# A change to a kernel

A Trainium2 kernel in Tile. Each change is traced through the code before it is run; then its result is given, and at the end why.

## The inputs

From the reference program:

~~~python
D_MODEL = 1024
BATCH = 1
SEQ = 256
DEPTH = 1
MEM_LEN = 256
HEAD_DIM = 64
MIX_WIDTH = D_MODEL
DA_WIDTH = MIX_WIDTH // 2
SB_WIDTH = MIX_WIDTH - DA_WIDTH
DA_HEADS = DA_WIDTH // (2 * HEAD_DIM)
DA_V = 2 * HEAD_DIM
SB_HEADS = SB_WIDTH // HEAD_DIM
DA_Q_COLS = DA_HEADS * 2 * HEAD_DIM
DA_K_COLS = DA_HEADS * 2 * HEAD_DIM
DA_V_COLS = DA_HEADS * DA_V
SB_COLS = SB_HEADS * HEAD_DIM
IN_COLS = DA_Q_COLS + DA_K_COLS + DA_V_COLS + 3 * SB_COLS
ROT_DIM = HEAD_DIM // 4
ROPE_THETA = 500000.0
X_HEADS = 4
X_HEAD_DIM = D_MODEL // X_HEADS
D_FF = 4 * D_MODEL
Q_BLOCK = 128
EPS = 1e-6
ROPE_THETA_2 = 10000.0
NORM_EPS = 1e-6
NEG = -1e30
NSA_HEADS = 12
NSA_KV_GROUPS = 3
NSA_HPG = NSA_HEADS // NSA_KV_GROUPS
CMP_BLOCK = 32
CMP_STRIDE = 16
CMP_HIDDEN = 256
SLC_BLOCK = 64
SLC_TOPK = 16
WIN_SIZE = 512
SLC_Q_BLOCK = 64
WIN_Q_BLOCK = 128
DIL_PAIRS = ((128, 1), (512, 4), (2048, 16))
DIL_GROUPS = len(DIL_PAIRS)
DIL_HPG = 4
DIL_HEADS = DIL_GROUPS * DIL_HPG
def setup_inputs(seed=0):
    out = dict(first_inputs(seed))
    for name, value in second_inputs(seed + 1).items():
        if name != "x":
            out[name + "_2"] = value
    return out
def setup_inputs(seed=0):
    import zlib
    import numpy as np
    out = dict(_drawn_inputs(seed))
    spreads = {}
    factors = {'lambda_k1': 3.127,
     'lambda_q2': 3.306,
     'g_subln': 4.834,
     'g_cross': 8.0,
     'g_mem': 8.0,
     'g_mlp': 3.211,
     'norm1_g_2': 7.557,
     'q_norm_a_2': 8.0,
     'k_norm_cmp_2': 8.0,
     'k_norm_slc_2': 8.0,
     'k_norm_win_2': 8.0,
     'cmp_k_pos_2': 5.913,
     'q_norm_b_2': 8.0,
     'k_norm_b_2': 8.0,
     'norm2_g_2': 8.825,
     'cmp_v_pos_2': 6.064}
    for name, (base, spread) in spreads.items():
        noise = np.random.default_rng([zlib.crc32(name.encode()), seed]).standard_normal(out[name].shape)
        drawn = base * np.exp(spread * noise) if base else spread * noise
        out[name] = __import__('jax').numpy.asarray(drawn.astype(out[name].dtype))
    for name, factor in factors.items():
        out[name] = (out[name] * factor).astype(out[name].dtype)
    return out
~~~

## The kernel

This version passes the check below. Parts that the changes do not touch are left out, as marked.

~~~python
import math
from contextlib import ExitStack
import numpy as np
import concourse.bass as bass
import concourse.tile as tile
from concourse import mybir
F32 = mybir.dt.float32
F32R = mybir.dt.float32r
I32 = mybir.dt.int32
AF = mybir.ActivationFunctionType
ALU = mybir.AluOpType
AX = mybir.AxisListType
PSUM = bass.MemoryType.PSUM
P = 128
T = 256
NT = 2
D = 1024
KC = 8
HD = 64
# ... lines 20 to 26 left out
NSA_H = 12
NSA_G = 3
# ... lines 29 to 35 left out
def shape_constants():
# ... lines 37 to 42 left out
    for w, d in DIL:
        parts = []
        for qo, ko in ((P, P), (P, 0)):
            diff = (q + qo) - (k + ko)
            ok = (diff >= 0) & (diff <= w) & (diff % d == 0)
            parts.append(np.where(ok, 0.0, BIG).astype(np.float32))
        rows.append(np.concatenate(parts, 1))
    c["masks"] = np.stack(rows, 1)
# ... lines 51 to 54 left out
    c["cmpmask"] = np.stack([np.where(okc, 0.0, BIG), np.where(okc, 1.0, 0.0)], 1).astype(np.float32)
# ... lines 56 to 64 left out
    c["ropec"] = np.tile(cs(cc), (NSA_G, 1, 1))
    c["inv1"] = np.power(np.float32(500000.0), -np.arange(0, 16, 2, dtype=np.float32) / np.float32(16)).astype(
        np.float32)[None, :]
    c["headsel"] = (np.arange(64)[:, None] // 16 == np.arange(4)[None, :]).astype(np.float32)
    return c
def two_pi_pieces():
    rest, out = 2 * math.pi, []
    for _ in range(4):
        e = math.floor(math.log2(rest)) - 6
        p = math.floor(rest / 2.0 ** e) * 2.0 ** e
        out.append(p)
# ... lines 76 to 82 stand in the diff
    def __init__(self, *gens):
        self.gens, self.debt = list(gens), 0.0
    def fill(self, us):
        self.debt += us
        while self.debt > 0 and self.gens:
            try:
                self.debt -= next(self.gens[0])
            except StopIteration:
                self.gens.pop(0)
        if not self.gens:
            self.debt = 0.0
    def flush(self):
        self.fill(1e9)
# ... lines 96 to 98 left out
class Builder:
    def __init__(self, ctx, tc, I, O):
        self.tc, self.nc, self.I, self.O = tc, tc.nc, I, O
# ... lines 102 to 105 left out
        self.ps = tp("psum", 1, space=PSUM)
# ... lines 107 to 120 left out
    def t(self, shape, tag, bufs=None, dt=F32, pool=None):
        self.n += 1
        name = f"{tag}_{self.n}"
        if bufs is None:
            n = int(np.prod(shape[1:]))
            _, tag, bufs = next(c for c in self.CLASSES if c[0] >= n)
        return (pool or self.sp).tile(list(shape), dt, name=name, tag=tag, bufs=bufs)
    def G(self, shape=(P, 512)):
        return self.t(shape, "G", 3, pool=self.ps)
    def Z(self, shape=(P, 512)):
        return self.t(shape, "Z", 2, pool=self.ps)
    def X(self, shape=(P, 512)):
        return self.t(shape, "X", 2, pool=self.ps)
    def Oo(self, shape=(P, 512)):
        return self.t(shape, "O", 1, pool=self.ps)
    def const(self, name, shape, dt=F32, src=None, temp=None):
        t = self.t(shape, temp, self.NP if temp == "p" else None) if temp else self.cp.tile(
# ... lines 138 to 140 left out
    NRAW, NPART, NP = 2, 9, 10
    def wunit(self, src, j, n, dmas=1):
        nc = self.nc
        raw = self.t([P, j, n], "wraw", self.NRAW, pool=self.wp)
        for i in range(dmas):
            js = slice(i * j // dmas, (i + 1) * j // dmas)
# ... lines 147 to 149 left out
        for j0 in range(0, j, rows):
            for c0 in range(0, n, cols):
# ... lines 152 to 154 left out
                nc.scalar.activation(hi, r, AF.Copy)
# ... lines 156 to 161 left out
    def wcols_ahead(self, w, c0):
# ... lines 163 to 167 left out
        for j in range(0, KC, 2):
            self.split1(hi[:, j:j + 2], lo[:, j:j + 2], raw[:, j:j + 2])
# ... lines 170 to 174 left out
    def mm3(self, out, w, x, first, last):
        mm = self.nc.tensor.matmul
        mm(out, w[0], x[0], start=first, stop=False, skip_group_check=True)
        mm(out, w[0], x[1], start=False, stop=False, skip_group_check=True)
        mm(out, w[1], x[0], start=False, stop=last, skip_group_check=True)
# ... lines 180 to 185 left out
    def split(self, hi, lo, chunk, gain, ks):
        for k in ks:
            self.split1(hi[:, k], lo[:, k], chunk(k), None if gain is None else gain[:, k:k + 1])
    def split1(self, hi, lo, c, g=None, scale=None):
        nc = self.nc
        if g is None and scale is None:
            nc.scalar.activation(hi, c, AF.Copy)
            nc.vector.tensor_tensor(out=lo, in0=c, in1=hi, op=ALU.subtract)
        else:
            s = g if g is not None else scale
            nc.scalar.activation(hi, c, AF.Copy, scale=s)
            nc.vector.scalar_tensor_tensor(out=lo, in0=c, scalar=s, in1=hi, op0=ALU.mult, op1=ALU.subtract)
# ... lines 198 to 207 left out
    def gemm_n(self, u, x, n, outs, where=None):
# ... lines 209 to 214 left out
        mm = self.nc.tensor.matmul
        for k in range(KC):
            w = u(k)
            for tt in range(NT):
                ts_ = slice(tt * P, (tt + 1) * P)
                first = k == 0 and (tt == 0 or 2 * n > 512)
                mm(outs[tt], x[0][:, k, ts_], w[0], start=first, stop=False, skip_group_check=True)
                mm(outs[tt], x[0][:, k, ts_], w[1], start=False, stop=False, skip_group_check=True)
                mm(outs[tt], x[1][:, k, ts_], w[0], start=False, stop=(k == KC - 1), skip_group_check=True)
            yield 0.00256 * n
    def acc_new(self):
        return [self.Z((P, 2, T)), self.X((P, 2, T)), self.Z((P, 2, T)), self.X((P, 2, T))]
    def acc_add(self, acc, w, j, x, first, last, ms=range(KC)):
        for m in ms:
            self.mm3(acc[m // 2][:, m % 2], w(j, m * P, m * P + P), x, first=(first and m % 2 == 0), last=last)
    def sumsq(self, x, gain2=None, square=None, whole=False):
        nc = self.nc
        acc = self.t([P, T], "ss")
        acc2 = None if gain2 is None else self.t([P, 2, T], "ss2")
        for k in range(0, KC, 2):
            s = self.t([P, 2, T], "sq2")
            if gain2 is not None:
# ... lines 237 to 239 left out
                if k:
                    nc.vector.tensor_tensor(out=acc2, in0=acc2, in1=s2, op=ALU.add)
# ... lines 242 to 245 left out
            if k == 0:
                nc.gpsimd.tensor_tensor(out=acc, in0=s[:, 0], in1=s[:, 1], op=ALU.add)
            elif k < KC - 2 or whole:
                for j in range(2):
                    nc.gpsimd.tensor_tensor(out=acc, in0=acc, in1=s[:, j], op=ALU.add)
        accs = [acc] if whole else [acc, s[:, 0], s[:, 1]]
        return accs if gain2 is None else (accs, [acc2[:, 0], acc2[:, 1]])
    def rsqrt(self, out, in_, scale):
# ... lines 254 to 256 left out
        nc.vector.tensor_scalar(out=v, in0=in_, scalar1=scale, scalar2=EPS, op0=ALU.mult, op1=ALU.add)
# ... lines 258 to 261 left out
        nc.vector.scalar_tensor_tensor(out=out, in0=v, scalar=1.5, in1=y, op0=ALU.add, op1=ALU.mult)
    def rstd_n(self, accs, n, tag):
        ps = self.Oo()
        for i, parts in enumerate(accs):
            for tt in range(NT):
                for j, a in enumerate(parts):
# ... lines 268 to 281 left out
    def row(self, r, tag):
        ps = self.Oo()
# ... lines 284 to 289 left out
        self.nc.scalar.activation(out, ps[:, :T], AF.Copy)
        return out
    def rstd_t(self, acc, n, tag):
        ps = self.Oo()
# ... lines 294 to 297 left out
    def transpose(self, out, in_):
        n = in_.shape[0]
        self.nc.tensor.transpose(out, in_, self.ident[:n, :n])
    def setup(self):
        nc, I = self.nc, self.I
# ... lines 303 to 311 left out
        self.g = {n: gains[:, 8 * i:8 * i + 8] for i, n in enumerate(GAINS)}
# ... lines 313 to 315 left out
        self.one = self.cp.tile([P, 1], F32, name="one")
# ... lines 317 to 323 left out
    def setup2(self):
        self.tri = self.const("tri", [P, P])
        self.masks = self.const("masks", [P, 4, 256])
        self.rope1()
        self.lam()
    def rope1(self):
        nc = self.nc
        pos = self.const("pos", [P, NT], I32)
        inv = self.const("inv1", [P, 8], src=self.I["inv1"].to_broadcast([P, 8]))
# ... lines 333 to 339 left out
        nc.vector.tensor_scalar(out=n, in0=ang, scalar1=1.0 / (2 * math.pi), scalar2=magic, op0=ALU.mult, op1=ALU.add)
        nc.vector.tensor_scalar(out=n, in0=n, scalar1=-magic, scalar2=None, op0=ALU.add)
        for p in two_pi_pieces():
            nc.vector.scalar_tensor_tensor(out=ang, in0=n, scalar=-p, in1=ang, op0=ALU.mult, op1=ALU.add)
# ... lines 344 to 348 left out
        self.with_tables("trig_and_small", nc.scalar.activation(pin, ang, AF.Copy), [lambda: nc.scalar.activation(self.sin1, ang, AF.Sin),
                                                lambda: nc.scalar.activation(n, ang, AF.Sin, scale=0.5)])
        nc.vector.tensor_tensor(out=n, in0=n, in1=n, op=ALU.mult)
        nc.vector.tensor_scalar(out=self.cos1, in0=n, scalar1=-2.0, scalar2=1.0, op0=ALU.mult, op1=ALU.add)
    def lam(self):
        nc = self.nc
        v = self.const("lambdas", [P, 4, HD], src=self.I["lambdas"].to_broadcast([P, 4, HD]), temp="lv")
# ... lines 356 to 359 left out
        nc.vector.tensor_reduce(out=s, in_=p, axis=AX.X, op=ALU.add)
        nc.scalar.activation(s, s, AF.Exp)
        nc.vector.tensor_tensor(out=self.lamb, in0=s[:, 0:1], in1=s[:, 1:2], op=ALU.subtract)
        nc.vector.tensor_scalar(out=self.lamb, in0=self.lamb, scalar1=LAM_INIT, scalar2=None, op0=ALU.add)
    def sb_project(self, act, half, rr, res):
# ... lines 365 to 369 left out
        rb = r[:, None, :].to_broadcast([P, 2, T])
# ... lines 371 to 375 left out
        for tt in range(NT):
            nc.scalar.activation(v[:, tt], o[tt], AF.Copy, scale=rn[:, tt:tt + 1])
        res += [q, k, v]
    def sb_heads(self, q, k, v, ys, F):
        nc, mm = self.nc, self.nc.tensor.matmul
        heads = [(c, a, slice(64 * a, 64 * a + 64)) for c in range(2) for a in range(2)]
        e = self.t([P, 4, 384], "sbe")
        zs = []
        for i, (c, a, rs) in enumerate(heads):
            z = (self.Z, self.X)[i % 2]()
            zs.append(z)
            mm(z[:, 0:256], k[rs, c, 0:P], q[rs, c], start=True, stop=True)
            mm(z[:, 256:384], k[rs, c, P:T], q[rs, c, P:T], start=False, stop=True, skip_group_check=True)
            nc.scalar.activation(e[:, i], z[:, :384], AF.Abs)
        F.fill(3)
        x = nc.scalar.activation(e, e, AF.Exp, scale=-1.0)
        self.with_tables("natural_log", x, [lambda: nc.scalar.activation(e, e, AF.Ln, bias=self.one)])
        F.fill(3)
        ps = []
        for i, z in enumerate(zs):
            s = self.t([P, 384], "p", self.NP)
            nc.vector.scalar_tensor_tensor(out=s, in0=z[:, :384], scalar=0.0, in1=e[:, i], op0=ALU.max, op1=ALU.add)
            for c0 in (0, 256):
                self.strict(s[:, c0:c0 + P])
            F.fill(0.7)
            mm(z[:, 0:256], self.tri, s[:, 0:256], start=False, stop=True, skip_group_check=True)
            mm(z[:, 128:256], self.nones, s[:, 256:384], start=False, stop=True, skip_group_check=True)
            mm(z[:, 256:384], self.tri, s[:, 256:384], start=False, stop=True, skip_group_check=True)
            p = self.t([P, 384], "p", self.NP)
            ps.append(p)
# ... lines 406 to 408 left out
        F.fill(1.5)
        for c in range(2):
            po = self.Oo((P, T))
            for i in (2 * c, 2 * c + 1):
                rs = heads[i][2]
                vs = slice(i * HD, (i + 1) * HD)
                mm(po[rs, P:T], v[:, 1, vs], ps[i][:, 256:384], start=True, stop=False, skip_group_check=True)
                mm(po[rs], v[:, 0, vs], ps[i][:, 0:256], start=False, stop=True, skip_group_check=True)
            self.split1(ys[c][0], ys[c][1], po)
            F.fill(1)
    def strict(self, x):
        self.nc.gpsimd.affine_select(out=x, in_=x, pattern=[[1, P]], compare_op=ALU.is_gt, fill=0.0, base=0,
                                     channel_multiplier=-1)
    def da_project(self, act, rn, res):
# ... lines 423 to 425 left out
        for u in (0, 2, 1, 3):
            o = []
            yield from self.gemm_n(self.wcols(w, 256 * u), act, 256, o)
            for tt in range(NT):
                nc.scalar.activation(qk[:, tt, 4 * u:4 * u + 4], o[tt], AF.Copy, scale=rn[:, tt:tt + 1])
        for u in range(2):
            o = []
            yield from self.gemm_n(self.wcols(w, 1024 + 256 * u), act, 256, o)
            for tt in range(NT):
                nc.scalar.activation(v[u][:, tt], o[tt], AF.Copy, scale=rn[:, tt:tt + 1])
            if u:
                continue
            for tt in range(NT):
                x = qk[:, tt]
                c = self.cos1[:, tt, None, :].to_broadcast([P, 16, 8])
                s = self.sin1[:, tt, None, :].to_broadcast([P, 16, 8])
# ... lines 442 to 447 left out
                nc.vector.tensor_tensor(out=x[:, :, 8:16], in0=a[:, 2], in1=a[:, 3], op=ALU.add)
# ... lines 449 to 460 left out
        ps = (where or self.X)()
# ... lines 462 to 465 left out
        ps = (where or self.X)()
# ... lines 467 to 469 left out
    def scores(self, q, k):
        mm = self.nc.tensor.matmul
        z = self.Z()
        mm(z[:, 0:256], q[:, P:T], k[:, 0:256], start=True, stop=True)
        mm(z[:, 256:384], q[:, 0:P], k[:, 128:256], start=True, stop=True)
        return z
    QS = (slice(0, 256), slice(256, 384))
    def masked_min(self, s, z1, z0, mask, m):
        for i, (z, mk) in enumerate(((z1, mask), (z0, mask[:, 0:P]))):
            self.nc.vector.tensor_tensor_reduce(out=s[:, self.QS[i]], in0=z, in1=mk, scale=1.0,
                                                scalar=3e38, op0=ALU.add, op1=ALU.min, accum_out=m[:, i:i + 1])
    def exps(self, s, m, sums):
        for i, sl in enumerate(self.QS):
            self.nc.scalar.activation(s[:, sl], s[:, sl], AF.Exp, scale=-1.0, bias=m[:, i:i + 1],
                                      accum_out=sums[:, i:i + 1])
    def scale_rows(self, p, f):
        a, b = self.QS
        self.nc.vector.tensor_scalar(out=p[:, a], in0=p[:, a], scalar1=f[:, 0:1], scalar2=None, op0=ALU.mult)
        self.nc.scalar.activation(p[:, b], p[:, b], AF.Copy, scale=f[:, 1:2])
    def probs_t(self, p):
        ps = self.X()
        self.transpose(ps[:, 0:P], p[:, 256:384])
        self.transpose(ps[:, P:T], p[:, P:T])
        self.transpose(ps[:, T:T + P], p[:, 0:P])
        pt = self.t([P, 384], "pt", 3)
        self.nc.scalar.activation(pt, ps[:, :384], AF.Copy)
        return pt
    def pv(self, po, v0, v1, pt, first, last):
        mm = self.nc.tensor.matmul
        mm(po[:, P:T], v1, pt[:, 256:384], start=first, stop=False, skip_group_check=True)
        mm(po, v0, pt[:, 0:256], start=False, stop=last, skip_group_check=True)
    def da_scores(self, q, k):
        nc = self.nc
        ps_, sums = [], self.t([P, 2, 2], "sum")
        for c in range(2):
            rs = slice(64 * c, 64 * c + 64)
# ... lines 506 to 512 left out
        nc.vector.reciprocal(out=r, in_=sums)
        nc.vector.tensor_scalar(out=r[:, 1], in0=r[:, 1], scalar1=self.lamb, scalar2=None, op0=ALU.mult)
        p0, p1 = ps_
        self.scale_rows(p1, r[:, 1])
        for i, sl in enumerate(self.QS):
# ... lines 518 to 520 left out
    def da_values(self, p, v0, v1, yh, yl, F):
        nc = self.nc
        pt = self.probs_t(p)
        F.fill(0.8)
        po = self.Oo((P, T))
        self.pv(po, v0, v1, pt, True, True)
        o = self.t([P, T], "dao")
        s = self.t([P, T], "sq")
        nc.scalar.activation(o, po, AF.Copy)
        nc.scalar.activation(s, po, AF.Square)
        F.fill(1)
        r = self.rstd_t(s, P, "dar")
        nc.vector.scalar_tensor_tensor(out=o, in0=o, scalar=self.gsub, in1=r, op0=ALU.mult, op1=ALU.mult)
        self.split1(yh, yl, o)
    def mem_project(self, mact, rr, mk, mv):
        nc, w = self.nc, self.I["w_xkv"]
        for u in range(4):
# ... lines 538 to 540 left out
            nc.vector.tensor_tensor(out=mk[:, 2 * u:2 * u + 2], in0=o[0], in1=mr[:, None, :].to_broadcast([P, 2, T]),
                                    op=ALU.mult)
        for u in range(4):
            o = []
            yield from self.gemm_n(self.wcols(w, D + 256 * u), mact, 256, o)
            for tt in range(NT):
                nc.scalar.activation(mv[:, tt, 256 * u:256 * u + 256], o[tt], AF.Copy, scale=mrn[:, tt:tt + 1])
    def rr(self, ss, tag):
        got = []
        def get():
            if not got:
                r = self.rstd_n([ss], D, tag + "n")
# ... lines 553 to 555 left out
    def mem_act(self):
# ... lines 557 to 560 left out
        ss = self.t([P, T], "ss")
        for k in range(0, KC, 2):
# ... lines 563 to 567 left out
            if k == 0:
                nc.gpsimd.tensor_tensor(out=ss, in0=s[:, 0], in1=s[:, 1], op=ALU.add)
            else:
                for j in range(2):
                    nc.gpsimd.tensor_tensor(out=ss, in0=ss, in1=s[:, j], op=ALU.add)
        return (hi, lo), [ss]
    def out_rows(self, wsrc, order, x, first, acc=None, evac=None):
        acc = acc or self.acc_new()
        for i, u in enumerate(order):
# ... lines 577 to 586 left out
    def block1(self):
        nc, I = self.nc, self.I
# ... lines 589 to 593 left out
        yc = lambda k: (y[0][:, k], y[1][:, k])
# ... lines 595 to 597 left out
        F = Filler(self.sb_project(act, 1, rr, sb[1]))
        self.sb_heads(*sb[0], [yc(4), yc(5)], F)
        F.flush()
        da = []
        F = Filler(self.da_project(act, rr()[1], da))
        self.sb_heads(*sb[1], [yc(6), yc(7)], F)
        mact, mss = self.mem_act()
        F.flush()
        mk = self.t([P, KC, T], "mk")
        mv = self.t([P, NT, D], "mv")
        F = Filler(self.mem_project(mact, self.rr(mss, "mrb"), mk, mv))
        qk, v = da
        qT, kT = self.da_transposed(qk)
        F.fill(1)
        ps_ = {}
        for h in range(DA_H + 1):
            if h < DA_H:
                ps_[h] = self.da_scores(qT[h], kT[h])
                F.fill(2.5)
            if h:
                g = h - 1
                vs = slice(g % 2 * P, (g % 2 + 1) * P)
                self.da_values(ps_.pop(g), v[g // 2][:, 0, vs], v[g // 2][:, 1, vs], *yc(g), F)
                F.fill(2.5)
        F.flush()
        h1 = self.t([P, KC, T], "h")
        def evac(mp, o):
            sl = slice(2 * mp, 2 * mp + 2)
            nc.vector.tensor_tensor(out=h1[:, sl], in0=o, in1=x[:, sl], op=ALU.add)
        self.out_rows(I["w_out"], (2, 3, 0, 1), yc, True, evac=evac)
        return self.cross(h1, mk, mv)
    def cross(self, h, mk, mv):
        nc, I = self.nc, self.I
# ... lines 631 to 638 left out
        def q_out(u):
            nc.vector.scalar_tensor_tensor(out=q[:, 2 * u:2 * u + 2], in0=outs[u], scalar=-1.0 / 16,
                                           in1=rr()[0][:, None, :].to_broadcast([P, 2, T]), op0=ALU.mult, op1=ALU.mult)
# ... lines 642 to 649 left out
        self.cross_values(p.pop(0), mv, 0, o)
# ... lines 651 to 653 left out
        self.cross_values(p.pop(1), mv, 1, o)
        p[3] = self.cross_scores(q, mk, 3)
        self.cross_values(p.pop(2), mv, 2, o)
        self.cross_values(p.pop(3), mv, 3, o)
        h2 = self.t([P, KC, T], "h")
        def evac(mp, a):
            sl = slice(2 * mp, 2 * mp + 2)
            nc.vector.tensor_tensor(out=h2[:, sl], in0=a, in1=h[:, sl], op=ALU.add)
        self.out_rows(I["w_xo"], range(4), oc, True, evac=evac)
        return h2
    def cross_scores(self, q, mk, h):
        nc, mm = self.nc, self.nc.tensor.matmul
        z = self.Z((P, 2, T))
        for tt in range(NT):
            for j in range(2):
                mm(z[:, tt], q[:, 2 * h + j, tt * P:(tt + 1) * P], mk[:, 2 * h + j], start=(j == 0), stop=(j == 1))
        m = self.t([P, 2], "mx")
        nc.vector.tensor_reduce(out=m, in_=z, axis=AX.X, op=ALU.min)
# ... lines 672 to 676 left out
        nc.vector.reciprocal(out=s, in_=s)
# ... lines 678 to 680 left out
    def cross_values(self, p, mv, h, o):
        nc, mm = self.nc, self.nc.tensor.matmul
        ps = self.X((P, 2, T))
        for kt in range(NT):
            for tt in range(NT):
                self.transpose(ps[:, kt, tt * P:(tt + 1) * P], p[:, tt, kt * P:(kt + 1) * P])
        pt = self.t([P, 2, T], "xpt")
        nc.scalar.activation(pt, ps, AF.Copy)
        po = self.Oo((P, 2, T))
        for j in range(2):
            for kt in range(NT):
                mm(po[:, j], mv[:, kt, (2 * h + j) * P:(2 * h + j + 1) * P], pt[:, kt], start=(kt == 0), stop=(kt == 1))
        self.split1(o[0][:, 2 * h:2 * h + 2], o[1][:, 2 * h:2 * h + 2], po)
    def mlp(self, h, gain, w_up, w_down, finish, aside=None):
# ... lines 695 to 697 left out
        ss, = self.sumsq(h, whole=True)
        a = {}
        def relu2(u, o):
# ... lines 701 to 707 left out
            self.split1(hi, lo, s)
# ... lines 709 to 716 left out
        for u in range(2, nu):
            run(self.gemm_t([self.wcols(w_up, 256 * u)], act, outs))
            relu2(u, outs[u])
            acc = self.out_rows(w_down, [u - 2], lambda k: a.pop(k), u == 2, acc)
            if aside:
                aside(u)
            if u == 2:
                r = self.rstd_t(ss, D, "rb")
# ... lines 725 to 727 left out
    def mlp_residual(self, h, out):
        nc = self.nc
        def finish(mp, acc, r2):
            sl = slice(2 * mp, 2 * mp + 2)
            t = self.t([P, 2, T], "mt", 2)
            nc.vector.tensor_tensor(out=t, in0=acc, in1=r2[:, None, :].to_broadcast([P, 2, T]), op=ALU.mult)
            nc.vector.tensor_tensor(out=out[:, sl], in0=t, in1=h[:, sl], op=ALU.add)
        return finish
    def before_block2(self, u):
# ... lines 737 to 741 left out
        if u == 13:
            self.ahead.append(self.wcols_ahead(w, 0))
    def setup_block2(self):
        nc, cp = self.nc, self.cp
        hg = self.const("headgains", [P, 6, HD], src=self.I["headgains"].to_broadcast([P, 6, HD]), temp="p")
        rope = self.const("rope2", [P, NT, 2, 32], temp="rope")
        self.ropec = self.const("ropec", [48, 2, 32])
        self.cmpmask = self.const("cmpmask", [P, 2, 2, 16])
# ... lines 750 to 755 left out
        for i in range(5):
# ... lines 757 to 759 left out
            self.rt.append(r)
# ... lines 761 to 764 left out
    def rope_table(self, out, g, cs):
        nc, n = self.nc, out.shape[0]
        two = lambda ap: ap.rearrange("p (a b) -> p a b", a=2)
        nc.vector.tensor_tensor(out=two(out[:, 0]), in0=two(g), in1=cs[:, 0, None, :].to_broadcast([n, 2, 32]),
# ... lines 769 to 772 left out
    def norm_rope(self, xs, tabs, outs, H):
# ... lines 774 to 778 left out
        ss = self.t([n, nt, H], "nss")
        rs = self.t([n, nt, H], "nrs")
        view = (lambda ap: ap) if len(dims) == 3 else (lambda ap: ap.rearrange("p (a h) d -> p a h d", a=dims[1]))
        v2 = (lambda ap: ap) if len(dims) == 3 else (lambda ap: ap.rearrange("p (a h) -> p a h", a=dims[1]))
        for tt, x in enumerate(xs):
            nc.scalar.activation(view(sq[:, tt].rearrange("p (h d) -> p h d", d=HD)), x, AF.Square)
        nc.vector.tensor_reduce(out=ss, in_=sq.rearrange("p t (h d) -> p t h d", d=HD), axis=AX.X, op=ALU.add)
        self.rsqrt(rs, ss, 1.0 / HD)
        for tt, x in enumerate(xs):
            xn = sq[:, tt].rearrange("p (h d) -> p h d", d=HD)
            r = v2(rs[:, tt])
            r = r[:, :, None].to_broadcast(dims) if len(dims) == 3 else r[:, :, :, None].to_broadcast(dims)
            nc.vector.tensor_tensor(out=view(xn), in0=x, in1=r, op=ALU.mult)
            b = self.t([n, H, HD], "nrb", 2)
            for i in range(2):
                o, f = slice(32 * i, 32 * i + 32), slice(32 - 32 * i, 64 - 32 * i)
                tab = tabs(tt, 1)
                tab = tab[:, None, o].to_broadcast([n, H, 32]) if len(tab.shape) == 2 else tab[:, :, o]
                nc.vector.tensor_tensor(out=b[:, :, o], in0=xn[:, :, f], in1=tab, op=ALU.mult)
            tab = tabs(tt, 0)
            tab = tab[:, None, :].to_broadcast([n, H, HD])
            nc.vector.tensor_tensor(out=xn, in0=xn, in1=tab, op=ALU.mult)
            nc.vector.tensor_tensor(out=outs[tt], in0=xn, in1=b, op=ALU.add)
    def blocks(self, kc2, v0, pos):
# ... lines 803 to 805 left out
        for g in range(3):
# ... lines 807 to 809 left out
            for j0, x in ((0, lo), (8, hi)):
                nc.vector.tensor_tensor(out=bk[:, j0:j0 + 8, g, 0:NCMP], in0=x,
                                        in1=pos[:, j0:j0 + 8, None].to_broadcast([P, 8, NCMP]), op=ALU.add)
        b2 = self.t([P, 16, 112], "bkh", dt=F32R)
        bv = bk.rearrange("p j g c -> p j (g c)")
        nc.vector.tensor_copy(b2[:, :, 48:64], self.zero.to_broadcast([P, 16, 16]))
        self.split1(b2[:, :, 0:48], b2[:, :, 64:112], bv)
        return b2
    def compress(self, b2, w1, res):
        nc = self.nc
        o = self.G()
        mm = nc.tensor.matmul
        for half in range(2):
            w = self.wunit(w1[half * 1024:(half + 1) * 1024, :].rearrange("(k p) n -> p k n", p=P), 8, 256)
            for k in range(8):
                kk = 8 * half + k
                wk = w(k)
                mm(o[0:112, 0:256], b2[:, kk], wk[0], start=(kk == 0), stop=False)
                mm(o[0:112, 0:256], b2[:, kk], wk[1], start=False, stop=(kk == 15))
# ... lines 829 to 831 left out
        nc.scalar.activation(t, o[64:112, 0:256], AF.Copy)
        nc.vector.tensor_tensor(out=x, in0=o[0:48, 0:256], in1=t, op=ALU.add)
        nc.scalar.activation(t, x, AF.Square)
        nc.vector.tensor_scalar(out=t, in0=t, scalar1=0.044715, scalar2=1.0, op0=ALU.mult, op1=ALU.add)
        nc.vector.tensor_tensor(out=t, in0=t, in1=x, op=ALU.mult)
        nc.vector.tensor_scalar(out=t, in0=t, scalar1=-50.0, scalar2=None, op0=ALU.max)
        ps = self.X()
# ... lines 839 to 844 left out
        nc.vector.tensor_scalar(out=e, in0=e, scalar1=1.0, scalar2=None, op0=ALU.add)
        nc.vector.reciprocal(out=e, in_=e)
        nc.vector.tensor_tensor(out=g.rearrange("p m c -> p (m c)"), in0=ps[:, 96:192], in1=e, op=ALU.mult)
        res.append(g)
    def nsa_project(self, act, rr, res, q0):
# ... lines 850 to 852 left out
        yield from self.gemm_t([self.ahead[0]], act, o, where=self.Z)
        yield from self.gemm_t([self.wcols(w, 1024, 128)], act, o, 1, self.Z)
        rb, rrn = rr()
        outs = [o[0][:, 0], o[0][:, 1], o[1][:, 0]]
        for i, o in enumerate(outs):
            for a in range(2):
                rs = slice(64 * a, 64 * a + 64)
                nc.vector.tensor_tensor(out=kc2[0:64, 2 * i + a], in0=o[rs], in1=rb[rs], op=ALU.mult)
                nc.vector.tensor_tensor(out=kc2[64:128, 2 * i + a, 0:255], in0=o[rs, 1:256], in1=rb[rs, 1:256],
# ... lines 862 to 864 left out
        kv = self.t([P, NT, 804], "kv")
        res += [kc2, kv]
        for u in range(3):
            o = []
            yield from self.gemm_n(self.wcols(w, 1152 + 268 * u, 268), act, 268, o, self.X if u == 1 else None)
            for tt in range(NT):
                nc.scalar.activation(kv[:, tt, 268 * u:268 * u + 268], o[tt], AF.Copy, scale=rrn[:, tt:tt + 1])
    def nsa_keys(self, kv):
        nc = self.nc
        gate = self.t([P, 3, NSA_H, 2], "gate")
        e = self.t([P, NT, 36], "gatee")
        nc.scalar.activation(e, kv[:, :, 768:804], AF.Exp, scale=-1.0)
        nc.vector.tensor_scalar(out=e, in0=e, scalar1=1.0, scalar2=None, op0=ALU.add)
        for tt in range(NT):
            nc.vector.reciprocal(out=gate[:, :, :, 1 - tt], in_=e[:, tt].rearrange("p (h b) -> p b h", b=3))
        kn = [self.t([P, 6, 2, HD], "kn") for _ in range(NT)]
# ... lines 881 to 887 stand in the diff
                for dst, h in ((kts, g), (ktw, 3 + g)):
# ... lines 889 to 895 stand in the diff
            mm(o[0:48, 0:HD], hk[:, m], self.w2k[:, m], start=(m == 0), stop=(m == 1))
        kc = self.t([48, 1, HD], "kcn")
        nc.scalar.activation(kc[:, 0], o[0:48, 0:HD], AF.Copy)
        kcn = self.t([48, 1, 2, HD], "kcd")
        self.norm_rope([kc], lambda tt, i: self.rtc[:, i], [kcn[:, :, 0]], 1)
# ... lines 901 to 907 stand in the diff
                [P, 3, 4, 16]))
        o = self.Oo()
        for g in range(3):
            for m in range(2):
                mm(o[0:64, g * HD:(g + 1) * HD], rep[:, m, g].rearrange("p r c -> p (r c)"), self.w2v[:, m],
                   start=(m == 0), stop=(m == 1))
        vx = self.t([64, 3, 4, HD], "vx")
# ... lines 915 to 921 stand in the diff
        ss = self.t([P, NT, 6], "nss")
        rs = self.t([P, NT, 6], "nrs")
        for tt, x in enumerate(xs):
            nc.scalar.activation(sq[:, tt].rearrange("p (a h d) -> p a h d", a=2, d=HD), x, AF.Square)
        nc.vector.tensor_reduce(out=ss, in_=sq.rearrange("p t (h d) -> p t h d", d=HD), axis=AX.X, op=ALU.add)
        self.rsqrt(rs, ss, 1.0 / HD)
        for tt, x in enumerate(xs):
            xn = sq[:, tt].rearrange("p (a h d) -> p a h d", a=2, d=HD)
            nc.vector.tensor_tensor(out=xn, in0=x, in1=rs[:, tt].rearrange("p (a h) -> p a h", a=2)[
                :, :, :, None].to_broadcast([P, 2, 3, HD]), op=ALU.mult)
            b = self.t([P, 6, HD], "nrb", 2)
            for j in range(2):
                tab = self.rt[1 + j][:, tt]
                hs = slice(3 * j, 3 * j + 3)
                for i in range(2):
                    o, f = slice(32 * i, 32 * i + 32), slice(32 - 32 * i, 64 - 32 * i)
                    nc.vector.tensor_tensor(out=b[:, hs, o], in0=xn[:, j, :, f],
                                            in1=tab[:, 1, None, o].to_broadcast([P, 3, 32]), op=ALU.mult)
                nc.vector.tensor_tensor(out=xn[:, j], in0=xn[:, j], in1=tab[:, 0, None, :].to_broadcast([P, 3, HD]),
                                        op=ALU.mult)
            x6 = sq[:, tt].rearrange("p (h d) -> p h d", d=HD)
            for i in range(2):
                nc.vector.tensor_tensor(out=kn[tt][:, :, i], in0=x6, in1=b, op=ALU.add)
    def nsa_queries(self, act, rrn, g, res, w=None):
        nc = self.nc
        q = self.t([P, NT, 4, HD], "qn")
        o = []
        yield from self.gemm_n(w or self.wcols(self.I["w_in_2"], 256 * g), act, 256, o)
        for tt in range(NT):
            nc.scalar.activation(q[:, tt], o[tt], AF.Copy, scale=rrn[:, tt:tt + 1])
        qs = [q[:, tt] for tt in range(NT)]
        self.norm_rope(qs, lambda tt, i: self.rt[0][:, tt, i], qs, 4)
        qt = self.t([P, 2, T], "qt")
        res += [qt, q]
# ... lines 956 to 991 stand in the diff
        cz3 = cz.rearrange("p r i c -> p (r i) c")
        nc.vector.tensor_tensor(out=cz3, in0=cz3, in1=mb, op=ALU.subtract)
        nc.scalar.activation(cz, cz, AF.Exp, scale=-1.0)
        sc = self.t([P, R, 2], "mx")
        nc.vector.tensor_reduce(out=sc, in_=cz, axis=AX.X, op=ALU.add)
        nc.vector.reciprocal(out=sc, in_=sc)
        nc.vector.tensor_tensor(out=sc, in0=sc, in1=gate[:, 0, R * g:R * g + R], op=ALU.mult)
# ... lines 999 to 1026 stand in the diff
        def transposed(n, i):
            xt = self.t([P, 3, T], "dxt")
            for g in range(3):
                (self.q_pair_t, self.k_pair_t)[i](xt[:, g], [nat[n][:, tt, 2 * g:2 * g + 2] for tt in range(NT)], WH(self))
                yield 0.4
            nat[n] = xt
        for u in range(9):
            o = []
            while 384 * len(nat) < 256 * (u + 1):
                nat.append(self.t([P, NT, 6, HD], "dn"))
            yield from self.gemm_n(self.wcols(w, 256 * u), act, 256, o)
            c = 256 * u
            while c < 256 * (u + 1):
                e = min(256 * (u + 1), (c // 384 + 1) * 384)
                x = nat[c // 384].rearrange("p t h d -> p t (h d)")
                for tt in range(NT):
                    nc.scalar.activation(x[:, tt, c % 384:c % 384 + e - c], o[tt][:, c - 256 * u:e - 256 * u], AF.Copy,
                                         scale=rrn[:, tt:tt + 1])
                i, pair = c // 384 % 3, c // 1152
                if e % 384 == 0 and i < 2:
                    xs = [nat[c // 384][:, tt] for tt in range(NT)]
                    self.norm_rope(xs, lambda tt, j: self.rt[3 + i][:, tt, j], xs, 6)
                    late.append((u + LATE, transposed(c // 384, i)))
                c = e
            while late and late[0][0] <= u:
                yield from late.pop(0)[1]
            if u >= 4 and 0 not in res and len(late) <= (u > 4):
                res[0] = nat[0:3]
# ... lines 1055 to 1092 stand in the diff
        gates.append(g)
        for u in range(4):
            o = []
            yield from self.gemm_t([self.wcols(self.I["w_in_2"], base + 256 * u)], act, o)
            nc.vector.tensor_tensor(out=g[:, 2 * u:2 * u + 2], in0=o[0], in1=rb[:, None, :].to_broadcast([P, 2, T]),
                                    op=ALU.mult)
    def block2(self, h):
        nc, I = self.nc, self.I
        hc = lambda k: h[:, k]
        act = self.act(hc, self.gg)
        ss, ss2 = self.sumsq(h, self.g["g_final"])
        rf, rrn = self.rstd_n([ss, ss2], D, "rrn")
        rb = self.row(rrn, "rb")
        rr = lambda: (rb, rrn)
        res = []
        qs = [[], [], []]
        run(self.nsa_project(act, rr, res, qs[0]))
        kc2, kv = res
        hk, hv = [], []
        keys = self.nsa_keys(kv)
        bs = [self.blocks(kc2, 0, self.pos_k), self.blocks(kc2, 3, self.pos_v)]
        F = Filler(self.nsa_queries(act, rrn, 1, qs[1]), self.compress(bs[0], I["cmp_k_w1_2"], hk),
                   self.nsa_queries(act, rrn, 2, qs[2]), self.compress(bs[1], I["cmp_v_w1_2"], hv))
        F.fill(FA)
# ... lines 1117 to 1137 stand in the diff
            nc.vector.scalar_tensor_tensor(out=h[:, k], in0=h[:, k], scalar=self.g["g_final"][:, k:k + 1],
                                           in1=rf, op0=ALU.mult, op1=ALU.mult)
        pin = self.t([P, 1], "pin")
        x = nc.scalar.activation(pin, gates[1][:, KC - 1, 0:1], AF.Copy)
        self.with_tables("exp_and_others", x, [lambda g=g: nc.scalar.activation(g, g, AF.Tanh, scale=0.5)
                                                for g in gates])
        mx = (self.t([P, KC, T], "acth", dt=F32R), self.t([P, KC, T], "actl", dt=F32R))
        def evac_a(mp, o):
            g = gates[0][:, 2 * mp:2 * mp + 2]
            nc.vector.scalar_tensor_tensor(out=g, in0=g, scalar=1.0, in1=o, op0=ALU.add, op1=ALU.mult)
        def evac_b(mp, o):
            sl = slice(2 * mp, 2 * mp + 2)
            g = gates[1][:, sl]
            nc.vector.scalar_tensor_tensor(out=g, in0=g, scalar=1.0, in1=o, op0=ALU.add, op1=ALU.mult)
            nc.vector.tensor_tensor(out=g, in0=g, in1=gates[0][:, sl], op=ALU.add)
            self.split1(mx[0][:, sl], mx[1][:, sl], g, scale=0.5)
        self.out_rows(I["w_o_a_2"], range(3), yc, True, evac=evac_a)
        acc = self.acc_new()
        w = self.wrows(I["w_o_b_2"], 0)
        for mp in range(4):
            for j in range(2):
                self.acc_add(acc, w, j, yc(6 + j), j == 0, j == 1, (2 * mp, 2 * mp + 1))
            evac_b(mp, acc[mp])
        x3 = self.t([P, KC, T], "h")
        def evac(mp, o):
            sl = slice(2 * mp, 2 * mp + 2)
            nc.vector.tensor_tensor(out=x3[:, sl], in0=o, in1=h[:, sl], op=ALU.add)
        self.out_rows(I["w_out_2"], range(4), lambda k: (mx[0][:, k], mx[1][:, k]), True, evac=evac)
        return x3
    def out_residual(self, h, out):
        nc = self.nc
        def finish(mp, acc, r2):
            sl = slice(2 * mp, 2 * mp + 2)
            t = self.t([P, 2, T], "mt")
            nc.vector.tensor_tensor(out=t, in0=acc, in1=r2[:, None, :].to_broadcast([P, 2, T]), op=ALU.mult)
            nc.vector.tensor_tensor(out=t, in0=t, in1=h[:, sl], op=ALU.add)
# ... lines 1174 to 1214 left out
~~~

## The check

Each version is built for the chip and then run in the instruction-level simulator with its race detector on. The run must end, and the outputs must be finite and agree with the reference within bounds. A version can fail by a data race, a semaphore race, a deadlock, NaN or inf, wrong values, a read of memory that it has not written, or a refusal by the build. The simulator fills memory that was never written with NaN and refuses most reads of bytes that still belong to an earlier tile. Tile gives a tile its slot at its first write; tiles of one tag take their slots in the order in which the code first writes them, while other ready work may be reordered; a deadlock over slots is found when the kernel is built. The race detector takes semaphore waits and drains, with what follows from them, as order. Queue order serves between TensorE's matmuls and transposes, except in the row-tile case below; on another engine it does not order a compute instruction's write after an earlier compute instruction's read, whatever the distance. It also counts as data races, when nothing orders them, two engines on one PSUM bank and 32-partition quadrant, reads included; two matmuls from different row tiles of one tiling mode into one bank and quadrant; and two Pool instructions in which different Q7 cores both read or both write the same 16 partitions, the cores being counted from each operand's start partition. A wait on an engine's compute instruction covers its earlier compute instructions. Most reads of SBUF or PSUM bytes last written under another tensor's name are refused, padding included.

## Change 1, to the kernel above

~~~diff
--- before.py
+++ after.py
@@ -76,7 +76,8 @@
         rest -= p
     out.append(rest)
     return out
-FA, FB = 12, 4
+FA, FB = 6, 4
+U0, U1, U2, U3, U4 = 1, 1, 1, 1, 1
 LATE = 2
 WH = lambda b: b.X
 class Filler:
@@ -881,7 +882,7 @@
         xs = [kv[:, tt, 0:768].rearrange("p (a b) -> p a b", b=384)[:, :, 0:192].rearrange("p a (h d) -> p a h d", d=HD)
               for tt in range(NT)]
         self.norm_rope_k(xs, kn)
-        kts = self.t([P, 3, 272], "kts")
+        kts = self.t([P, 3, 256], "kts")
         ktw = self.t([P, 3, 256], "ktw")
         def transposed():
             for g in range(3):
@@ -889,7 +890,7 @@
                     self.k_pair_t(dst[:, g, 0:256], [kn[tt][:, h] for tt in range(NT)])
             return kts, ktw, gate
         return transposed
-    def cmp_keys(self, hk, hv, kts):
+    def cmp_keys(self, hk, hv):
         nc, mm = self.nc, self.nc.tensor.matmul
         o = self.Oo()
         for m in range(2):
@@ -901,7 +902,8 @@
         nc.vector.tensor_copy(kcn[:, :, 1], kcn[:, :, 0])
         ps = self.X()
         self.transpose(ps[:, 0:48], kcn.rearrange("p a b d -> p (a b d)"))
-        nc.vector.tensor_copy(kts[:, :, 256:272], ps[:, 0:48].rearrange("p (g c) -> p g c", c=16))
+        kct = self.t([P, 48], "kct")
+        nc.scalar.activation(kct, ps[:, 0:48], AF.Copy)
         rep = self.t([P, 2, 3, 4, 16], "hvrep")
         for m in range(2):
             nc.vector.tensor_copy(rep[:, m], hv[:, m].rearrange("p (g c) -> p g c", c=16)[:, :, None, :].to_broadcast(
@@ -915,7 +917,7 @@
         ov = o[0:64, 0:192].rearrange("p (g d) -> p g d", d=HD)
         for h in range(4):
             nc.scalar.activation(vx[:, :, h], ov, AF.Copy, scale=self.headsel[:, h:h + 1])
-        return vx
+        return kct, vx
     def norm_rope_k(self, xs, kn):
         nc = self.nc
         sq = self.t([P, NT, 6 * HD], "nsq")
@@ -956,36 +958,16 @@
     def nsa_queries_t(self, qt, q):
         for c in range(2):
             self.q_pair_t(qt[:, c], [q[:, tt, 2 * c:2 * c + 2] for tt in range(NT)])
-    def nsa_group(self, g, qt, kv, kts, ktw, vx, gate, yc, F, us):
-        nc, mm = self.nc, self.nc.tensor.matmul
-        R = 4
-        cz = self.t([P, R, 2, 16], "cz")
-        sums = self.t([P, 2, R, 2], "sum")
-        mask = self.masks[:, 0]
-        ps_ = {}
+    def nsa_cmp(self, g, qt, kct, gate):
+        nc, R = self.nc, 4
+        z = self.Z((P, R, 2, 16))
         for r in range(R):
             rs = slice(64 * (r % 2), 64 * (r % 2) + 64)
-            q = qt[rs, r // 2]
-            z = self.Z()
-            mm(z[:, 0:272], q[:, P:T], kts[rs, g], start=True, stop=True)
-            mm(z[:, 272:416], q[:, 0:P], kts[rs, g, P:272], start=True, stop=True)
-            s = self.t([P, 384], "p", self.NP)
-            m = self.t([P, 2], "mx")
-            self.masked_min(s, z[:, 0:256], z[:, 272:400], mask, m)
-            nc.vector.tensor_tensor(out=cz[:, r], in0=z[:, 128:416].rearrange("p (a b) -> p a b", b=144)[:, :, 128:144],
-                                    in1=self.cmpmask[:, 0], op=ALU.add)
-            self.exps(s, m, sums[:, 0, r])
-            ps_[0, r] = s
-            z = self.scores(q, ktw[rs, g])
-            s = self.t([P, 384], "p", self.NP)
-            m = self.t([P, 2], "mx")
-            self.masked_min(s, z[:, 0:256], z[:, 256:384], mask, m)
-            self.exps(s, m, sums[:, 1, r])
-            ps_[1, r] = s
-            F.fill(us)
-        f = self.t([P, 2, R, 2], "rec")
-        nc.vector.reciprocal(out=f, in_=sums)
-        nc.vector.tensor_tensor(out=f, in0=f, in1=gate[:, 1:3, R * g:R * g + R], op=ALU.mult)
+            for i in range(2):
+                self.nc.tensor.matmul(z[:, r, i], qt[rs, r // 2, (1 - i) * P:(2 - i) * P], kct[rs, 16 * g:16 * g + 16],
+                            start=(r == 0 and i == 0), stop=True, skip_group_check=True)
+        cz = self.t([P, R, 2, 16], "cz")
+        nc.vector.tensor_tensor(out=cz, in0=z, in1=self.cmpmask[:, 0:1].to_broadcast([P, R, 2, 16]), op=ALU.add)
         m = self.t([P, R, 2], "mx")
         nc.vector.tensor_reduce(out=m, in_=cz, axis=AX.X, op=ALU.min)
         mb = m.rearrange("p r i -> p (r i)")[:, :, None].to_broadcast([P, 2 * R, 16])
@@ -999,28 +981,48 @@
         nc.vector.tensor_tensor(out=cz3, in0=cz3, in1=sc.rearrange("p r i -> p (r i)")[:, :, None].to_broadcast(
             [P, 2 * R, 16]), op=ALU.mult)
         pc = self.t([P, 2, R, 16], "pc")
+        nc.vector.tensor_tensor(out=pc.rearrange("p i r c -> p r i c"), in0=cz,
+                                in1=self.cmpmask[:, 1:2].to_broadcast([P, R, 2, 16]), op=ALU.mult)
+        return pc
+    def nsa_cmp_t(self, pc):
+        pct = self.t([64, T], "pct")
+        ps = self.X()
         for i in range(2):
-            nc.vector.tensor_tensor(out=pc[:, i], in0=cz[:, :, i], in1=self.cmpmask[:, 1, i, None, :].to_broadcast(
-                [P, R, 16]), op=ALU.mult)
-        pct = self.t([64, T], "pct")
-        for c in range(2):
-            po = self.Oo((P, T))
-            for r in (2 * c, 2 * c + 1):
-                rs = slice(64 * (r % 2), 64 * (r % 2) + 64)
-                for b in range(2):
-                    p = ps_[b, r]
-                    self.scale_rows(p, f[:, b, r])
-                    pt = self.probs_t(p)
-                    F.fill(us / 2)
-                    vs = slice(192 + 384 * b + HD * g, 192 + 384 * b + HD * g + HD)
-                    self.pv(po[rs], kv[:, 0, vs], kv[:, 1, vs], pt, b == 0, False)
-                if r == 0:
-                    ps = self.X()
-                    for i in range(2):
-                        self.transpose(ps[0:64, (1 - i) * P:(2 - i) * P], pc[:, i].rearrange("p r c -> p (r c)"))
-                    nc.scalar.activation(pct, ps[0:64, :T], AF.Copy)
-                mm(po[rs], vx[:, g, r], pct, start=False, stop=True, skip_group_check=True)
-            self.split1(*yc(2 * g + c), po)
+            self.transpose(ps[0:64, (1 - i) * P:(2 - i) * P], pc[:, i].rearrange("p r c -> p (r c)"))
+        self.nc.scalar.activation(pct, ps[0:64, :T], AF.Copy)
+        return pct
+    def nsa_scores(self, g, c, qt, kts, ktw, gate, F, us):
+        nc = self.nc
+        sums = self.t([P, 2, 2, 2], "sum")
+        ps_ = {}
+        for a in range(2):
+            rs = slice(64 * a, 64 * a + 64)
+            for b, kt in enumerate((kts, ktw)):
+                z = self.scores(qt[rs, c], kt[rs, g])
+                s = self.t([P, 384], "p", self.NP)
+                m = self.t([P, 2], "mx")
+                self.masked_min(s, z[:, 0:256], z[:, 256:384], self.masks[:, 0], m)
+                self.exps(s, m, sums[:, b, a])
+                ps_[a, b] = s
+                F.fill(us)
+        f = self.t([P, 2, 2, 2], "rec")
+        nc.vector.reciprocal(out=f, in_=sums)
+        h = 4 * g + 2 * c
+        nc.vector.tensor_tensor(out=f, in0=f, in1=gate[:, 1:3, h:h + 2], op=ALU.mult)
+        return ps_, f
+    def nsa_values(self, g, c, ps_, f, kv, vx, pct, y, F, us):
+        po = self.Oo((P, T))
+        for a in range(2):
+            rs = slice(64 * a, 64 * a + 64)
+            for b in range(2):
+                p = ps_[a, b]
+                self.scale_rows(p, f[:, b, a])
+                pt = self.probs_t(p)
+                F.fill(us)
+                vs = slice(192 + 384 * b + HD * g, 192 + 384 * b + HD * g + HD)
+                self.pv(po[rs], kv[:, 0, vs], kv[:, 1, vs], pt, b == 0, False)
+            self.nc.tensor.matmul(po[rs], vx[:, g, 2 * c + a], pct, start=False, stop=True, skip_group_check=True)
+        self.split1(*y, po)
     def dil_project(self, act, rrn, res):
         nc, w = self.nc, self.I["w_dil"]
         nat, late = [], []
@@ -1055,38 +1057,33 @@
         for _, g in late:
             yield from g
         res[1] = nat[3:6]
-    def dil_pair(self, qt, kt, v, y, F, us):
-        nc = self.nc
-        po = self.Oo((P, T))
-        heads = []
-        for a in range(2):
-            rs = slice(64 * a, 64 * a + 64)
-            ms = self.t([P, 3, 2], "mx")
-            ss = []
-            for g in range(3):
-                z = self.scores(qt[rs, g], kt[rs, g])
-                s = self.t([P, 384], "p", self.NP)
-                self.masked_min(s, z[:, 0:256], z[:, 256:384], self.masks[:, 1 + g], ms[:, g])
-                ss.append(s)
-                F.fill(us / 2)
-            m = self.t([P, 2], "mx")
-            nc.vector.tensor_reduce(out=m, in_=ms.rearrange("p g i -> p i g"), axis=AX.X, op=ALU.min)
-            sums = self.t([P, 3, 2], "sum")
-            for g in range(3):
-                self.exps(ss[g], m, sums[:, g])
-            f = self.t([P, 2], "rec")
-            nc.vector.tensor_reduce(out=f, in_=sums.rearrange("p g i -> p i g"), axis=AX.X, op=ALU.add)
-            nc.vector.reciprocal(out=f, in_=f)
-            heads.append((ss, f))
-        for a, (ss, f) in enumerate(heads):
-            rs = slice(64 * a, 64 * a + 64)
-            for g in range(3):
-                self.scale_rows(ss[g], f)
-                pt = self.probs_t(ss[g])
-                F.fill(us / 2)
-                vs = slice(2 * g + a, 2 * g + a + 1)
-                self.pv(po[rs], v[:, 0, 2 * g + a], v[:, 1, 2 * g + a], pt, g == 0, g == 2)
-        self.split1(*y, po)
+    def dil_scores(self, a, qt, kt, F, us):
+        nc = self.nc
+        rs = slice(64 * a, 64 * a + 64)
+        ms = self.t([P, 3, 2], "mx")
+        ss = []
+        for g in range(3):
+            z = self.scores(qt[rs, g], kt[rs, g])
+            s = self.t([P, 384], "p", self.NP)
+            self.masked_min(s, z[:, 0:256], z[:, 256:384], self.masks[:, 1 + g], ms[:, g])
+            ss.append(s)
+            F.fill(us)
+        m = self.t([P, 2], "mx")
+        nc.vector.tensor_reduce(out=m, in_=ms.rearrange("p g i -> p i g"), axis=AX.X, op=ALU.min)
+        sums = self.t([P, 3, 2], "sum")
+        for g in range(3):
+            self.exps(ss[g], m, sums[:, g])
+        f = self.t([P, 2], "rec")
+        nc.vector.tensor_reduce(out=f, in_=sums.rearrange("p g i -> p i g"), axis=AX.X, op=ALU.add)
+        nc.vector.reciprocal(out=f, in_=f)
+        return ss, f
+    def dil_values(self, a, po, ss, f, v, F, us):
+        rs = slice(64 * a, 64 * a + 64)
+        for g in range(3):
+            self.scale_rows(ss[g], f)
+            pt = self.probs_t(ss[g])
+            F.fill(us)
+            self.pv(po[rs], v[:, 0, 2 * g + a], v[:, 1, 2 * g + a], pt, g == 0, g == 2)
     def gate_project(self, act, rb, base, gates):
         nc = self.nc
         g = self.t([P, KC, T], "gm")
@@ -1117,21 +1114,43 @@
         kts, ktw, gate = keys()
         F.fill(FB)
         self.nsa_queries_t(*qs[0])
-        F.flush()
-        vx = self.cmp_keys(hk[0], hv[0], kts)
+        F.fill(1)
         y = (self.t([P, KC, T], "acth", dt=F32R), self.t([P, KC, T], "actl", dt=F32R))
         yc = lambda k: (y[0][:, k], y[1][:, k])
         dil, gates = {}, []
+        sc, pct = {}, {}
+        sc[0, 0] = self.nsa_scores(0, 0, qs[0][0], kts, ktw, gate, F, U0)
+        sc[0, 1] = self.nsa_scores(0, 1, qs[0][0], kts, ktw, gate, F, U0)
+        F.flush()
         F = Filler(self.gate_project(act, rb, 4260, gates), self.dil_project(act, rrn, dil),
                    self.gate_project(act, rb, 5284, gates))
+        kct, vx = self.cmp_keys(hk[0], hv[0])
+        F.fill(2)
+        pc = self.nsa_cmp(0, qs[0][0], kct, gate)
         for g in range(NSA_G):
-            if g:
-                self.nsa_queries_t(*qs[g])
-            self.nsa_group(g, qs[g][0], kv, kts, ktw, vx, gate, yc, F, 2.0)
+            if g + 1 < NSA_G:
+                self.nsa_queries_t(*qs[g + 1])
+            F.fill(1)
+            pct = self.nsa_cmp_t(pc)
+            for c in range(2):
+                self.nsa_values(g, c, *sc.pop((g, c)), kv, vx, pct, yc(2 * g + c), F, U2)
+                if g + 1 < NSA_G:
+                    sc[g + 1, c] = self.nsa_scores(g + 1, c, qs[g + 1][0], kts, ktw, gate, F, U1)
+                    if c == 0:
+                        pc = self.nsa_cmp(g + 1, qs[g + 1][0], kct, gate)
+                else:
+                    while 0 not in dil:
+                        F.fill(1.0)
+                    sc[0, c] = self.dil_scores(c, *dil[0][:2], F, U3)
         for pair in range(2):
-            while pair not in dil:
-                F.fill(1.0)
-            self.dil_pair(*dil[pair], yc(6 + pair), F, 2.0)
+            po = self.Oo((P, T))
+            for a in range(2):
+                self.dil_values(a, po, *sc.pop((pair, a)), dil[pair][2], F, U4)
+                if pair == 0:
+                    while 1 not in dil:
+                        F.fill(1.0)
+                    sc[1, a] = self.dil_scores(a, *dil[1][:2], F, U3)
+            self.split1(*yc(6 + pair), po)
         F.flush()
         rf = self.row(rf, "rf")
         for k in range(KC):
~~~

### Trace

1. Hunks in order.
- Constants: `FA` 12 to 6; `U0..U4` = 1, filler pacing.
- `nsa_keys`: `kts` shrinks to [P,3,256].
- `cmp_keys`: drops `kts`, adds SBUF tile `kct` [P,48], written by ScalarE from an X bank, and returns it.
- `nsa_group` is split. `nsa_cmp` takes one Z tile `z` [P,4,2,16] for 8 matmuls, then `cz` and `pc`. `nsa_cmp_t` uses X and `pct`. `nsa_scores` uses Z, tag "p", `sums` and `f` [P,2,2,2]. `nsa_values` uses tag O.
- `dil_pair` is split into `dil_scores` and `dil_values`; `po` is passed in.
- `block2`: the `F.flush()` moves behind two `nsa_scores` calls, and the scores of the next group are issued before the values of the current one finish.

2. `kts` and `kct`. `k_pair_t(dst[:, g, 0:256], ...)` fills all 256 columns of the smaller `kts`, and `scores` reads `k[:, 0:256]` and `k[:, 128:256]`. `kct` is written whole by `nc.scalar.activation(kct, ps[:, 0:48], AF.Copy)`; ScalarE may read PSUM. The transpose of `kcn` (48 × 128) writes `ps[:, 0:48]` on 128 partitions, with the key duplicated in both halves by `tensor_copy(kcn[:, :, 1], kcn[:, :, 0])`. `kct[rs, 16*g:16*g+16]` at g = 2 covers columns 32 to 47, inside the 48 written.

3. The matmuls of `nsa_cmp`, by hand. `z` is 4·2·16 = 128 fp32, or 512 bytes, inside one 2 KiB bank. The output `z[:, r, i]` spans partitions 0 to 127, so all four quadrants.
- r=0: `rs` = 0:64; i=0 writes columns 0:16 with start=True, i=1 writes 16:32.
- r=1: `rs` = 64:128; columns 32:48 and 48:64.
- r=2: `rs` = 0:64; columns 64:96.
- r=3: `rs` = 64:128; columns 96:128.

The written-bits come first. The one start=True clears the bank on all quadrants, and the seven later matmuls hit disjoint columns with clear bits and overwrite. The values would be right if the writes landed in order.

4. Row tiles in that loop. Both operands, `qt[rs, r // 2, ...]` and `kct[rs, ...]`, have 64 partitions and start at partition 0 or 64. The Trainium skill, "TensorE: Matmul & The Clock Gate", states that the row of a matmul's tile position follows the partition where its operands start. So r=0 and r=2 run on row tile 0, and r=1 and r=3 on row tile 64, all with K=64, M=128: one tiling mode. Is anything but queue order between (r=0, i=1) and (r=1, i=0)? They are adjacent TensorE instructions. Both need only `qt` and `kct`, which the first already waited for, and they write disjoint columns of `z`. No instruction of another engine touches `z` until `tensor_tensor(out=cz, in0=z, ...)` after the loop, and no `F.fill` stands in the loop. The Trainium skill, "PSUM — Partial Sum Buffer", states that different row tiles cannot write one bank at the same time, that software must synchronise them, and that two such writes into one bank and quadrant raise the collision error. Tile gives two TensorE instructions queue order only, and the check does not accept queue order across row tiles. The removed code took `z = self.Z()` afresh inside the r loop, so each tile had a single `rs`, and reuse of a Z slot waited on the VectorE readers. That ordering is gone. The finding is a PSUM conflict between row tiles in the first call, `self.nsa_cmp(0, ...)`, on every schedule.

5. Other matmuls across row tiles. `scores` takes a new Z tile per call with one `rs`. In `nsa_values`, `pv` contracts over 128 partitions, and `matmul(po[rs], vx[:, g, 2*c+a], pct)` uses 64 rows starting at 0 for every a. No second row tile of one mode enters the O bank.

6. Slots of tag "p" (`NP` = 10). The two early `nsa_scores` calls hold 4 + 4 = 8 tiles.
- g=0, c=0: values free 4, scores of (1,0) take 4, again 8.
- g=1 repeats this, peak 8.
- g=2, c=0: 4 held plus 3 from `dil_scores`, 7; c=1: 3 + 3 = 6.
- The pair loop stays at 6.

Ten slots are enough for the printed users. The allocations of `t`, `x` and `e` in `compress` are left out.

7. Tag O has one slot. Does any filler need `Oo` while `po` is open? The printed projections use `gemm_n` and `gemm_t`, `compress` uses `self.G()`, and `transposed` uses `WH`, which is X. In the pair loop `po` stays open across `dil_scores`, which takes Z only. `cmp_keys` takes and reads its O tiles before the first `nsa_values`. The default pools of `gemm_n` and `gemm_t` are left out; the printed lines form no cycle.

8. Size-class tags. `f` of two score sets, `kct` (live to the last `nsa_cmp`), `pc` and `gate` are now live together under tags from `CLASSES`. That table is left out, so the count cannot be formed. A build deadlock from it is not shown by the printed lines.

9. Writers before readers. `hk[0]` and `hv[0]` are used after `F.flush()`, so both `compress` generators have appended. `qs[1]` and `qs[2]` are complete by the same flush, before `nsa_queries_t(*qs[g + 1])`. `pct` for group g is made from `pc` at the top of the trip, before `pc` is rebound at c == 0. At g=2 the keys `sc[0, c]` are reused for the dilated heads; the earlier (0,0) and (0,1) were popped at g=0. `dil[0]` is set as `nat[0:3]` once `late` has drained; `res[1]` follows the final drain, and the `while` loops fill until each exists.

10. Index meaning. i=0 uses query columns P:2P, as the old first matmul used `q[:, P:T]`. `gate[:, 1:3, h:h+2]` with h = 4g+2c is [P,2,2,2] in (branch, head, tile) order, as `sums[:, b, a]` is. `vx[:, g, 2*c+a]` matches the old r. `cmpmask[:, 0:1]` broadcasts over its size-1 axis to [P,4,2,16], and the VectorE add has one PSUM input, which is legal. In `pv`, `first` at b == 0 clears only the two quadrants of `po[rs]`, so head a=1 leaves head a=0 intact. The arithmetic agrees with the earlier version.

11. Weighing. Step 4 is certain on every schedule: adjacent matmuls from row tiles 0 and 64 write one bank on the same quadrants with no wait between them. A slot deadlock at build would come earlier, but it rests on omitted lines (steps 6 to 8) and is only possible. The forecast is a data race at the (r=1, i=0) matmul of the first `nsa_cmp`.

Verdict before the run: it fails with a data race (chance of passing: 7 in 100).

### Result

The version failed with a data race.

~~~text
PsumBankConflict: PSUM bank conflict (core 0): PE WRITE(Z_1146_6542) and the earlier PE WRITE(Z_1146_6542) both use PSUM bank 4, partitions 0-31, and nothing orders them: the earlier instruction is PE instruction #3836 and engine PE is only synchronized with PE instructions through #3831. PSUM collision: two Tensor Engine matmuls from different row tiles (stationary operands at SBUF partitions 0 and 64, tiling mode 64x128) write the same PSUM bank quadrant (partitions 0-127 and 0-127) without ordering. The PE array runs different row tiles of one tiling mode concurrently; on trn2 this is NRT error 1004 (PSUM_COLLISION) at 4 or more fp32 columns per matmul and silently wrong sums at 1-2 columns.
Prior Instruction I-6544 :  PE Matmult out=[dt.float32@Z_1146_6542_set+16:[[128, 128], [1, 16]]] in=[dt.float32@kct_1131_6481_set:[[48, 64], [1, 16]], dt.float32@qt_945_5689_set:[[512, 64], [1, 128]]] start_tensor_calc=False stop_tensor_calc=True tile_size=(64, 128) tile_position=(0, 0) 
Current Instruction I-6545 :  PE Matmult out=[dt.float32@Z_1146_6542_set+32:[[128, 128], [1, 16]]] in=[dt.float32@kct_1131_6481_set+3072:[[48, 64], [1, 16]], dt.float32@qt_945_5689_set+32896:[[512, 64], [1, 128]]] start_tensor_calc=False stop_tensor_calc=True tile_size=(64, 128) tile_position=(64, 0) 
~~~

## Trying a fix

Step 4 found it. Prior I-6544 is (r=0, i=1) with `kct` at partition 0, tile_position (0, 0), Z_1146_6542 offset 16; current I-6545 is (r=1, i=0), tile_position (64, 0), offset 32. Bank 4 is shared, and PE is synchronised only through #3831, before #3836.

~~~diff
--- before.py
+++ after.py
@@ -961,12 +961,15 @@
     def nsa_cmp(self, g, qt, kct, gate):
         nc, R = self.nc, 4
-        z = self.Z((P, R, 2, 16))
+        zs = (self.Z((P, 2, 2, 16)), self.X((P, 2, 2, 16)))
         for r in range(R):
             rs = slice(64 * (r % 2), 64 * (r % 2) + 64)
             for i in range(2):
-                self.nc.tensor.matmul(z[:, r, i], qt[rs, r // 2, (1 - i) * P:(2 - i) * P], kct[rs, 16 * g:16 * g + 16],
-                            start=(r == 0 and i == 0), stop=True, skip_group_check=True)
+                self.nc.tensor.matmul(zs[r % 2][:, r // 2, i], qt[rs, r // 2, (1 - i) * P:(2 - i) * P],
+                                      kct[rs, 16 * g:16 * g + 16], start=(r < 2 and i == 0), stop=True,
+                                      skip_group_check=True)
         cz = self.t([P, R, 2, 16], "cz")
-        nc.vector.tensor_tensor(out=cz, in0=z, in1=self.cmpmask[:, 0:1].to_broadcast([P, R, 2, 16]), op=ALU.add)
+        for a in range(2):
+            nc.vector.tensor_tensor(out=cz.rearrange("p (c a) i k -> p a c i k", a=2)[:, a], in0=zs[a],
+                                    in1=self.cmpmask[:, 0:1].to_broadcast([P, 2, 2, 16]), op=ALU.add)
         m = self.t([P, R, 2], "mx")
         nc.vector.tensor_reduce(out=m, in_=cz, axis=AX.X, op=ALU.min)
~~~

Heads 0 and 2 write only the Z bank from row tile 0, heads 1 and 3 only the X bank from row tile 64. Each bank has one start=True, and the two adds fill all of `cz`. The failing version was built, so its slots held; the patch adds one short X tile with no filler inside. An order fault further on, in the scores or values, may still have been hidden, but passing is likely. Chance of passing: 86 in 100.

The patched version passed the check.

The pass confirms the row-tile conflict and bears out the forecast on slots; the patched version was not run on a chip. The patch cures the fault: it adds no wait between the two row tiles, which now write separate banks. It gives up the single add and takes an X slot besides the Z slot until the second add has read it. The rest of the change stays.

## Why change 1 failed

The rule that decides the case stands in the message and in the Trainium skill, "PSUM — Partial Sum Buffer": different row tiles may not write one bank and quadrant at the same time, software must keep them apart, and disjoint columns do not help. Before the change, `nsa_group` took `z = self.Z()` per head, so each tile saw one `rs`. A chip would be harmed too (not run): the skill page gives error 1004 from 4 columns per matmul, and each matmul here writes 16.

The trace in hindsight. Step 4 decided it and holds. Steps 6 to 8 rested on left-out lines: the allocations in `compress`, the default pools of `gemm_n` and `gemm_t`, and `CLASSES`. The first result settles that doubt: the kernel built and reached the simulator, so Tile found no slot deadlock. That run stopped at the race, so the values behind steps 9 and 10 are supported only by the patched version, which keeps the `block2` order and the same columns of `qt` and `kct` for each head. The trace named no second fault, and the passing run showed none.

To carry over. When a change gathers several small matmuls into one PSUM tile, list the start partition of each matmul's operands and the quadrants of its output. Within one tiling mode, operands that start in different row tiles (here 64 rows at 0 and at 64) need separate PSUM tiles, or a wait or an explicit drain between them, wherever their outputs would share a bank and quadrant, even on disjoint columns.
